# A change to a kernel

A Trainium2 kernel in Tile. Each change is traced through the code before it is run; then its result is given, and at the end why.

## The inputs

From the reference program:

~~~python
D_MODEL = 1024
BATCH = 1
SEQ = 512
DEPTH = 1
D_CONV = D_MODEL // 2
CONV_WIDTH = 31
GROUP_DIM = 64
N_HEADS = 8
N_KV_HEADS = 2
HEAD_DIM = 64
D_ATTN = N_HEADS * HEAD_DIM
D_KV = N_KV_HEADS * HEAD_DIM
WINDOW = 128
BLOCK = 128
D_IN = 2 * D_CONV + D_ATTN + 2 * D_KV
N_GROUPS = 4
EXPERTS_PER_GROUP = 8
N_EXPERTS = N_GROUPS * EXPERTS_PER_GROUP
TOP_K = 2
D_EXPERT = D_MODEL // 4
ALPHA = (2.0 * DEPTH) ** 0.25
BETA = (8.0 * DEPTH) ** -0.25
EPS = 1e-5
NEG_INF = -1e30
kernel_name = "hymba_conformer_swa_sink_hmoe_deepnorm_adaln"
_drawn_inputs = setup_inputs
def setup_inputs(seed: int = 0) -> dict:
    key = jax.random.key(seed)
    ks = jax.random.split(key, 32)
    L, D = DEPTH, D_MODEL
    nrm = lambda k, shp, s: jax.random.normal(k, shp, jnp.float32) * s
    col_scale = jnp.concatenate([
        jnp.full((2 * D_CONV,), BETA), jnp.ones((D_ATTN + D_KV,)), jnp.full((D_KV,), BETA)])
    return {
        "x": nrm(ks[0], (BATCH, SEQ, D), 1.0),
        "c": nrm(ks[1], (BATCH, D), 1.0),
        "w_ada": nrm(ks[2], (L, D, 6 * D), 0.5 * D ** -0.5),
        "b_ada": nrm(ks[3], (L, 6 * D), 0.02),
        "w_in": nrm(ks[4], (L, D, D_IN), D ** -0.5) * col_scale,
        "b_in": nrm(ks[5], (L, D_IN), 0.02),
        "conv_w": nrm(ks[6], (L, CONV_WIDTH, D_CONV), CONV_WIDTH ** -0.5),
        "conv_b": nrm(ks[7], (L, D_CONV), 0.02),
        "conv_ln_g": 1.0 + nrm(ks[8], (L, D_CONV), 0.02),
        "conv_ln_b": nrm(ks[9], (L, D_CONV), 0.02),
        "conv_out_g": 1.0 + nrm(ks[10], (L, D_CONV), 0.02),
        "sinks": nrm(ks[11], (L, N_HEADS), 0.5),
        "attn_out_g": 1.0 + nrm(ks[12], (L, D_ATTN), 0.02),
        "w_out": nrm(ks[13], (L, D_CONV + D_ATTN, D), (D_CONV + D_ATTN) ** -0.5 * BETA),
        "b_out": nrm(ks[14], (L, D), 0.02),
        "ln1_g": 1.0 + nrm(ks[15], (L, D), 0.02),
        "ln1_b": nrm(ks[16], (L, D), 0.02),
        "w_router_group": nrm(ks[17], (L, D, N_GROUPS), D ** -0.5),
        "b_router_group": nrm(ks[18], (L, N_GROUPS), 0.01),
        "w_router_expert": nrm(ks[19], (L, D, N_EXPERTS), D ** -0.5),
        "b_router_expert": nrm(ks[20], (L, N_EXPERTS), 0.01),
        "w_gate": nrm(ks[21], (L, N_EXPERTS, D, D_EXPERT), D ** -0.5 * BETA),
        "w_up": nrm(ks[22], (L, N_EXPERTS, D, D_EXPERT), D ** -0.5 * BETA),
        "w_down": nrm(ks[23], (L, N_EXPERTS, D_EXPERT, D), D_EXPERT ** -0.5 * BETA),
        "ln2_g": 1.0 + nrm(ks[24], (L, D), 0.02),
        "ln2_b": nrm(ks[25], (L, D), 0.02),
    }
def setup_inputs(seed=0):
    import zlib
    import numpy as np
    out = dict(_drawn_inputs(seed))
    spreads = {}
    factors = {'b_ada': 4.806,
     'b_in': 5.545,
     'conv_b': 7.882,
     'conv_ln_g': 8.0,
     'conv_ln_b': 8.0,
     'conv_out_g': 8.0,
     'sinks': 8.0,
     'attn_out_g': 8.0,
     'b_out': 8.0,
     'ln1_g': 2.848,
     'ln1_b': 2.85,
     'w_router_group': 4.556,
     'b_router_group': 8.0,
     'w_router_expert': 4.519,
     'b_router_expert': 8.0,
     'w_gate': 4.15,
     'w_up': 3.991,
     'w_down': 4.012,
     'ln2_g': 2.859,
     'ln2_b': 2.806}
    for name, (base, spread) in spreads.items():
        noise = np.random.default_rng([zlib.crc32(name.encode()), seed]).standard_normal(out[name].shape)
        drawn = base * np.exp(spread * noise) if base else spread * noise
        out[name] = __import__('jax').numpy.asarray(drawn.astype(out[name].dtype))
    for name, factor in factors.items():
        out[name] = (out[name] * factor).astype(out[name].dtype)
    return out
~~~

## The kernel

This version passes the check below. Parts that the changes do not touch are left out, as marked.

~~~python
from contextlib import ExitStack
import concourse.bass as bass
import concourse.tile as tile
from concourse import mybir
from concourse.masks import make_identity
from concourse._compat import with_exitstack
F32 = mybir.dt.float32
F32R = mybir.dt.float32r
BF = mybir.dt.bfloat16
I32 = mybir.dt.int32
U32 = mybir.dt.uint32
AF = mybir.ActivationFunctionType
ALU = mybir.AluOpType
ET = mybir.EngineType
AX = mybir.AxisListType
P = 128
SEQ = 512
D = 1024
NB = 4
KD = 8
NE = 32
FE = 256
DC = 512
TAPS = 31
ALPHA = 2.0 ** 0.25
EPS = 1e-5
BIGN = -1e30
NOSLOT = 4096.0
@with_exitstack
def hymba_block(ctx, tc, x, c, w_ada, b_ada, w_in, b_in, conv_w, conv_b, conv_ln_g, conv_ln_b,
# ... lines 31 to 37 left out
    def pool(name, bufs=1, **kw):
        return ctx.enter_context(tc.tile_pool(name=name, bufs=bufs, **kw))
# ... lines 40 to 44 left out
    ps = ps1.enter_context(tc.tile_pool(name="ps", bufs=1, space=bass.MemoryType.PSUM))
    mid = ExitStack()
    pm_ = mid.enter_context(tc.tile_pool(name="mid", bufs=1))
    p1 = ExitStack()
    ph = p1.enter_context(tc.tile_pool(name="ph", bufs=1, side="right"))
    pc1 = p1.enter_context(tc.tile_pool(name="cst1", bufs=1, side="right"))
    inp = ExitStack()
    pi = inp.enter_context(tc.tile_pool(name="inp", bufs=1, side="right"))
    def psA(name):
        return ps.tile([P, 512], F32, tag="A", name=name, bufs=4)
    def psB(name):
        return ps.tile([P, 512], F32, tag="B", name=name, bufs=2)
    def pstp(name):
        return ps.tile([P, 512], F32, tag="tp", name=name, bufs=2)
    def w4(name, dt=F32):
        return pr.tile([P, D], dt, tag="w4", name=name, bufs=4)
    def k2(name, dt=F32):
        return ph.tile([P, 512], dt, tag="k2", name=name, bufs=3)
    def bcast(ap, n):
        return bass.AP(tensor=ap.tensor, offset=ap.offset, ap=[[0, n]] + [list(a) for a in ap.ap])
    V, S, G = nc.vector, nc.scalar, nc.gpsimd
    class InOrder:
        def matmul(self, *a, **kw):
            return tc.keep_in_program_order(nc.tensor.matmul(*a, **kw))
        def transpose(self, *a, **kw):
            return tc.keep_in_program_order(nc.tensor.transpose(*a, **kw))
    T = InOrder()
    class Ring:
        def __init__(self, pl, n):
            self.pl, self.n, self.todo, self.out, self.end = pl, n, [], 0, 0
        def push(self, key, load):
            self.todo.append((key, load))
            self.pump()
        def pump(self):
            while self.todo and self.out < self.end + self.n:
                key, load = self.todo.pop(0)
                ck[key] = self.pl.tile([P, 2048], F32, tag="ck", name="ck_" + "_".join(map(str, key)))
                load(ck[key])
                self.out += 1
        def done(self, n=1):
            self.end += n
            self.pump()
    ck = {}
    RW, RS = Ring(ringW, NRW), Ring(ringS, NRS)
# ... lines 89 to 91 left out
    xacc = cst.tile([P, NB, D], F32, name="xacc")
# ... lines 93 to 97 left out
    def later_load(dst, src):
        small_loads.append((dst, src))
    def some(n):
        for _ in range(min(n, len(small_loads))):
            nc.sync.dma_start(*small_loads.pop(0))
    def stage_rows(key, src, n):
        r = nrow[0]
        rows[key] = r
        nrow[0] += n
        later_load(stg[r:r + n, :], src)
# ... lines 108 to 120 left out
    bm = pc1.tile([P, 2, 512], F32, tag="bm", name="bm")
# ... lines 122 to 124 left out
    sinkb = pc1.tile([P, 8], F32, name="sinkb")
    later_load(sinkb, bcast(sinks[0], P))
    brb = pc1.tile([P, 40], F32, name="brb")
# ... lines 128 to 130 left out
    wr = pc1.tile([P, KD, 40], F32, name="wr")
# ... lines 132 to 134 left out
    l1g = cst.tile([P, KD], F32, name="l1g")
    later_load(l1g, ln1_g[0].rearrange("(p k) -> p k", k=KD))
    l1b = cst.tile([P, KD], F32, name="l1b")
    later_load(l1b, ln1_b[0].rearrange("(p k) -> p k", k=KD))
    def load_ada0(i, h):
        def go(t):
            src = w_ada[4 * h * P:4 * (h + 1) * P, 0:2048].rearrange("(kk p) (v q n) -> p kk v q n", kk=4, v=2, q=4)
            tv = t.rearrange("p (kk v n) -> p kk v n", kk=4, v=2)
            for kk in range(4):
                nc.sync.dma_start(tv[:, kk], src[:, kk, :, i, :])
                if i and kk % 2:
                    some(1)
        return go
    def load_in(c0, c1=None):
        def go(t):
            tv = t.rearrange("p (k c) -> p k c", k=KD)
            if c1 is None:
                nc.sync.dma_start(tv, w_in[:, c0:c0 + 256].rearrange("(k p) c -> p k c", p=P))
            else:
                for s, c_ in enumerate((c0, c1)):
                    nc.sync.dma_start(tv[:, :, s * P:(s + 1) * P], w_in[:, c_:c_ + P].rearrange("(k p) c -> p k c", p=P))
        return go
    def load_ada(s, k):
        return lambda t: nc.sync.dma_start(t, w_ada[k * P:(k + 1) * P, s * 2048:(s + 1) * 2048])
    def load_quarter(i):
        cs = slice(i * 256, (i + 1) * 256)
        RS.push(("a0", i, 0), load_ada0(i, 0))
        nc.sync.dma_start(xacc[:, :, cs], x[:, cs].rearrange("(b p) n -> p b n", p=P))
        RS.push(("a0", i, 1), load_ada0(i, 1))
        for g in range(2):
            tv = ck["u", g].rearrange("p (k c) -> p k c", k=KD)[:, 2 * i:2 * i + 2, :]
            nc.sync.dma_start(tv, w_in[cs, g * DC:g * DC + 256].rearrange("(k p) c -> p k c", p=P))
    for g in range(2):
        RW.push(("u", g), lambda t: None)
    load_quarter(0)
    load_quarter(1)
    ident = cst.tile([P, P], F32, name="ident")
    make_identity(nc, ident)
    identb = pc1.tile([P, P], BF, name="identb")
    G.tensor_copy(identb, ident)
    sel = pc1.tile([P, 1], F32, name="sel")
    V.tensor_reduce(sel, ident[:, 0:P:32], axis=AX.X, op=ALU.add)
    bd = pc1.tile([P, P], F32, name="bd")
# ... lines 178 to 180 left out
    gsc = pc1.tile([P, 1], F32, name="gsc")
    V.memset(gsc, 1.0)
    V.memset(gsc[0:64, :], 1.0 / ALPHA)
    on512 = pc1.tile([P, P], F32, name="on512")
    V.memset(on512, 1.0 / DC)
    onesb = pc1.tile([P, P], BF, name="onesb")
    V.memset(onesb, 1.0)
    triu = pc1.tile([P, P], BF, name="triu")
    G.affine_select(out=triu, in_=onesb, pattern=[[1, P]], compare_op=ALU.is_gt, fill=0.0,
                    base=0, channel_multiplier=-1)
    maskf = k2("maskf")[:, 0:256]
    V.memset(maskf, 0.0)
    G.affine_select(out=maskf[:, 0:128], in_=maskf[:, 0:128], pattern=[[1, P]],
                    compare_op=ALU.is_gt, fill=BIGN, base=0, channel_multiplier=-1)
    G.affine_select(out=maskf[:, 128:256], in_=maskf[:, 128:256], pattern=[[-1, P]],
                    compare_op=ALU.is_ge, fill=BIGN, base=0, channel_multiplier=1)
    maskb = pc1.tile([P, 256], BF, name="maskb")
    G.tensor_copy(maskb, maskf)
    iota1 = cst.tile([P, 512], F32, name="iota1")
    G.iota(iota1, pattern=[[1, 512]], base=0, channel_multiplier=0, allow_small_or_imprecise_dtypes=True)
    iota0 = cst.tile([P, 32], F32, name="iota0")
    G.iota(iota0, pattern=[[1, 32]], base=0, channel_multiplier=0, allow_small_or_imprecise_dtypes=True)
    epst = cst.tile([P, 1], F32, name="epst")
    V.memset(epst, EPS)
    mhalf = cst.tile([P, 1], F32, name="mhalf")
    V.memset(mhalf, -0.5)
    s4 = pc1.tile([P, NB, 2, 4], F32, name="s4")
# ... lines 208 to 210 left out
    tp = pstp("tp_stc")
    T.transpose(tp[:, 0:24], stc, ident[0:24, 0:24])
    colc = pc1.tile([P, 24], F32, name="colc")
    V.tensor_copy(colc, tp[:, 0:24])
    sil = pc1.tile([P, KD], F32, name="sil")
    S.activation(sil, colc[:, 0:KD], AF.Sigmoid)
    V.tensor_mul(sil, sil, colc[:, 0:KD])
    crep = pc1.tile([P, KD, 32], F32, tag="crep", name="crep")
    V.tensor_copy(crep, sil[:, :, None].to_broadcast([P, KD, 32]))
    bsc1 = pc1.tile([P, KD], F32, name="bsc1")
    V.tensor_scalar(bsc1, colc[:, 16:24], 1.0, None, op0=ALU.add)
    col = pc1.tile([P, 64], F32, name="col")
    cw = pc1.tile([P, NB, 32], F32, name="cw")
    def C(key, i=0, n=1):
        r = rows[key] + i
        return col[:, r:r + n]
    def columns():
        tp = pstp("tp_stg")
        T.transpose(tp[:, 0:64], stg, ident[0:64, 0:64])
        V.tensor_copy(col, tp[:, 0:64])
        tp = pstp("tp_cw")
        for g in range(4):
            T.transpose(tp[:, g * 32:g * 32 + TAPS], cws[:, g * P:(g + 1) * P], ident[:TAPS, :TAPS])
        V.tensor_copy(cw[:, :, 0:TAPS], tp[:, :P].rearrange("p (g t) -> p g t", t=32)[:, :, 0:TAPS])
    xT = ph.tile([P, KD, SEQ], F32, tag="b16", name="xT", bufs=1)
    def x_t(k):
        tp = pstp("tp_x")
        for b in range(NB):
            T.transpose(tp[:, b * P:(b + 1) * P], xacc[:, b, k * P:(k + 1) * P], ident)
        (V.tensor_copy if k % 2 else S.copy)(xT[:, k, :], tp)
    def ada0(acc, i, h):
        t = ck["a0", i, h].rearrange("p (kk n) -> p kk n", kk=4)
        for j in range(4):
            T.matmul(acc[j * 32:(j + 1) * 32, :], crep[:, 4 * h + j, :], t[:, j, :], start=h == 0, stop=h == 1,
                     tile_position=(0, j * 32))
        RS.done()
    sh1 = pc1.tile([P, KD], F32, name="sh1")
    sc1 = pc1.tile([P, KD], F32, name="sc1")
    def finish0(acc, i):
        ms = pi.tile([P, 512], F32, tag="ms0", name="ms0")
        V.tensor_copy(ms[:, 0:256], acc[:, 0:256])
        S.copy(ms[:, 256:512], acc[:, 256:512])
        pc = pstp("pc0")[:, 0:4]
        for q in range(4):
            T.matmul(pc[:, q:q + 1], ms[:, q * P:(q + 1) * P], sel, start=True, stop=True)
        ks = slice(2 * i, 2 * i + 2)
        V.tensor_add(sc1[:, ks], pc[:, 2:4], bsc1[:, ks])
        V.tensor_add(sh1[:, ks], pc[:, 0:2], colc[:, 8 + 2 * i:10 + 2 * i])
    hh = pi.tile([P, KD, SEQ], F32R, name="hh")
    hl = pi.tile([P, KD, SEQ], F32R, name="hl")
    def h_hi(k):
        if k % 2:
            V.tensor_scalar(hh[:, k, :], xT[:, k, :], sc1[:, k:k + 1], sh1[:, k:k + 1], op0=ALU.mult, op1=ALU.add)
        else:
            S.activation(hh[:, k, :], xT[:, k, :], AF.Identity, bias=sh1[:, k:k + 1], scale=sc1[:, k:k + 1])
    def h_lo(k):
        V.tensor_scalar(xT[:, k, :], xT[:, k, :], sc1[:, k:k + 1], sh1[:, k:k + 1], op0=ALU.mult, op1=ALU.add)
        V.tensor_sub(hl[:, k, :], xT[:, k, :], hh[:, k, :].bitcast(F32))
    vp = pm_.tile([P, 4, 30 + SEQ], F32, name="vp")
    V.memset(vp[:, :, 0:30], 0.0)
    kT = pm_.tile([P, SEQ], F32, name="kT")
    vt = pm_.tile([P, NB, P], F32, name="vt")
    units = []
    def src_u(g, half):
        if g < 2:
            return lambda: [ck["u", half].rearrange("p (k c) -> p k c", k=KD)[:, :, g * P:(g + 1) * P]]
        return lambda: [ck["u", g].rearrange("p (k c) -> p k c", k=KD)[:, :, half * P:(half + 1) * P]]
    def src_q(j):
        return lambda: [ck["q", s].rearrange("p (k c) -> p k c", k=KD)[:, :, j * 64:(j + 1) * 64] for s in range(2)]
    def src_kv(half):
        return lambda: [ck["kv",].rearrange("p (k c) -> p k c", k=KD)[:, :, half * P:(half + 1) * P]]
    def split(u, a):
        srcs = units[u][1]()
        hi, lo = [pi.tile([P, 512], F32R, tag="w2", name=n, bufs=8).rearrange("p (k c) -> p k c", k=4)
# ... lines 285 to 294 left out
    def split4(u, i):
        src = units[u][1]()[0][:, 2 * i:2 * i + 2, :]
        t = pi.tile([P, 512], F32R, tag="w2", name="w4", bufs=8).rearrange("p (s k c) -> p s k c", s=2, k=2)
        S.activation(t[:, 0], src, AF.Copy)
        G.tensor_sub(t[:, 1], src, t[:, 0].bitcast(F32))
        return t[:, 0], t[:, 1]
    def mm4(acc, w, i, n):
        for k in range(2):
            T.matmul(acc, w[n == 1][:, k, :], (hh, hh, hl)[n][:, 2 * i + k, :], start=i == 0 and n == 0 and k == 0,
                     stop=i == 3 and n == 2 and k == 1)
    def mm(acc, w, a):
        hi, lo = w
        for i, (l, r) in enumerate(((hi, hh), (lo, hh), (hi, hl))):
            for k in range(4):
                T.matmul(acc, l[:, k, :], r[:, 4 * a + k, :], start=a == 0 and i == 0 and k == 0,
                         stop=a == 1 and i == 2 and k == 3)
    vtaps, ptaps = [], []
    def conv_groups(gs):
        yps = {}
        def v(g, j):
            if j == 0:
                V.tensor_scalar(y[:, g, :], vp[:, g, 0:SEQ], cw[:, g, 0:1], C("cb", g), op0=ALU.mult, op1=ALU.add)
            else:
                V.scalar_tensor_tensor(y[:, g, :], vp[:, g, j:j + SEQ], cw[:, g, j:j + 1], y[:, g, :],
                                       op0=ALU.mult, op1=ALU.add)
        def p(g, j):
            if j == 1:
                yps[g] = pm_.tile([P, SEQ], F32, tag="yp", name="yp", bufs=2)
                S.activation(yps[g], vp[:, g, j:j + SEQ], AF.Copy, scale=cw[:, g, j:j + 1])
                return
            t = pm_.tile([P, SEQ], F32, tag="yt", name="yt", bufs=2)
            S.activation(t, vp[:, g, j:j + SEQ], AF.Copy, scale=cw[:, g, j:j + 1])
            G.tensor_tensor(yps[g], yps[g], t, op=ALU.add)
        def m(g):
            G.tensor_tensor(y[:, g, :], y[:, g, :], yps[g], op=ALU.add)
        vs = [0] + list(range(NPT + 1, TAPS))
        vtaps.extend(lambda g=g, j=j: v(g, j) for j in vs for g in gs)
        ptaps.extend(lambda g=g, j=j: p(g, j) for j in range(1, NPT + 1) for g in gs)
        ptaps.extend(lambda g=g: m(g) for g in gs)
    def fill(nv, np_):
        for lst, n in ((vtaps, nv), (ptaps, np_)):
            for _ in range(min(n, len(lst))):
                lst.pop(0)()
    held = {}
    def post_ua(g, acc):
        held[g] = acc
    def post_ub(g, acc):
        sg = pm_.tile([P, 512], F32, tag="sg", name="sg", bufs=2)
        S.activation(sg, acc, AF.Sigmoid, bias=C("bu", 4 + g))
        V.scalar_tensor_tensor(vp[:, g, 30:], held[g], C("bu", g), sg, op0=ALU.add, op1=ALU.mult)
        if g % 2:
            conv_groups((g - 1, g))
        if g:
            RW.done(2 if g == 1 else 1)
    def post_q(j, acc):
        S.activation(qT[:, j, :], acc, AF.Identity, bias=C("bq", j))
        if j == 3:
            RW.done(2)
    def post_k(acc):
        S.activation(kT, acc, AF.Identity, bias=C("bkv", 0))
    def post_v(acc):
        vT = pm_.tile([P, 512], F32, tag="sg", name="vT", bufs=2)
        S.activation(vT, acc, AF.Identity, bias=C("bkv", 1))
        held["v"] = vT
        RW.done()
    def v_t():
        tp = pstp("tp_v")
        for b in range(NB):
            T.transpose(tp[:, b * P:(b + 1) * P], held["v"][:, b * P:(b + 1) * P], ident)
        V.tensor_copy(vt.rearrange("p b c -> p (b c)"), tp)
    for g in range(4):
        units.append((f"u{g}a", src_u(g, 0), lambda a, g=g: post_ua(g, a)))
        units.append((f"u{g}b", src_u(g, 1), lambda a, g=g: post_ub(g, a)))
    for j in range(4):
        units.append((f"q{j}", src_q(j), lambda a, j=j: post_q(j, a)))
    units.append(("k", src_kv(0), post_k))
    units.append(("v", src_kv(1), post_v))
    modd = dram.tile([2, 4, 512], F32, name="modd")
    flat = modd.rearrange("s j n -> s (j n)")
    def later():
        for s in (1, 2):
# ... lines 376 to 388 left out
            yield
            nc.sync.dma_start(modd[s - 1], ms[0:P:32, :])
            yield
    lat = later()
    def step(n):
        for _ in range(n):
            next(lat, None)
# ... lines 396 to 413 left out
    def modulated(i):
        finish0(accs0[i], i)
        for f in (h_hi, h_lo):
            for k in (2 * i, 2 * i + 1):
                f(k)
    def warm(n):
        T.matmul(pstp("warm")[:, 0:n], on512, bm[:, 0, 0:n], start=True, stop=True)
# ... lines 421 to 449 left out
    y = ph.tile([P, KD, SEQ], F32, tag="b16", name="y", bufs=1)
# ... lines 451 to 456 left out
    T = nc.tensor
    ctx.enter_context(tc.manual_schedule())
    for i, (u, a) in enumerate(half):
# ... lines 460 to 464 left out
        if i % 2 == 0:
            step(1)
        fill(VF[i], PF[i])
        if a:
            units[u][2](accs[u])
    inp.close()
    rws = ExitStack()
    pr0 = rws.enter_context(tc.tile_pool(name="rows0", bufs=1, side="right", reuse_waits="tile"))
    row = {}
    att = ExitStack()
    pa_ = att.enter_context(tc.tile_pool(name="att", bufs=1, side="right", reuse_waits="tile"))
    def load_wo(o):
        def go(t):
            tv = t.rearrange("p (k c) -> p k c", k=2)
            if o < 2:
                nc.sync.dma_start(tv, w_out[o * 256:(o + 1) * 256, :].rearrange("(k p) c -> p k c", p=P))
            else:
                wv = w_out[512:1024, :].rearrange("(s j c) n -> s c j n", s=2, j=4)
                for s in range(2):
                    nc.sync.dma_start(tv[s * 64:(s + 1) * 64], wv[s][:, 2 * (o - 2):2 * (o - 1), :])
        return go
    for o in range(4):
        RS.push(("wo", o), load_wo(o))
    yA = qT
    def exp_table():
        S.preload_act_table_set("natural_log_exp_and_others")
    def rstd(pm, nm, rt=None, bias=epst):
        if rt is None:
            rt = pa_.tile([P, 512], F32, tag="t2", name=nm, bufs=4)
        S.activation(rt, pm, AF.Ln, **({} if bias is None else {"bias": bias}))
        S.activation(rt, rt, AF.Exp, scale=-0.5)
        return rt
    sinkj = pc1.tile([P, 8], F32, name="sinkj")
    V.tensor_copy(sinkj.rearrange("p (h s j) -> p h s j", h=2, s=2), sinkb.rearrange("p (s h j) -> p h s j", s=2, h=2))
    st_ = {}
    def keys(b):
        k0 = 0 if b else 1
        return k0, slice((b - 1 + k0) * P, (b + 1) * P)
    def scores(b, h):
        k0, ks = keys(b)
        mb = maskb[:, None, k0 * P:].to_broadcast([P, 2, 256 - k0 * P])
        two = [psA("sc").rearrange("p (j n) -> p j n", j=2) for s in range(2)]
        for s in range(2):
            T.matmul(two[s][:, :, k0 * P:], identb, mb, start=True, stop=False, skip_group_check=True)
        for j in range(2):
            for s in range(2):
                r = slice(s * 64, (s + 1) * 64)
                T.matmul(two[s][:, j, k0 * P:], qT[r, 2 * h + j, b * P:(b + 1) * P], kT[r, ks],
                         start=False, stop=True, tile_position=(s * 64, 0), skip_group_check=True)
        st_[b, h] = two
    def maxima(b, h):
        k0 = keys(b)[0]
        if h == 0:
            st_[b, "ex"] = pa_.tile([P, 4, 2, 256], F32, tag="ex", name="ex", bufs=2)
            st_[b, "s"] = [pa_.tile([P, 8], F32, tag=n, name=n, bufs=2) for n in ("nm", "es", "rs")]
        nm, es, rs = st_[b, "s"]
        hs = slice(4 * h, 4 * h + 4)
        for s in range(2):
            V.tensor_reduce(nm[:, 4 * h + 2 * s:4 * h + 2 * s + 2], st_[b, h][s][:, :, k0 * P:], axis=AX.X, op=ALU.max)
        V.scalar_tensor_tensor(nm[:, hs], nm[:, hs], 0.125, sinkj[:, hs], op0=ALU.mult, op1=ALU.max)
        V.tensor_sub(es[:, hs], sinkj[:, hs], nm[:, hs])
        V.tensor_scalar(nm[:, hs], nm[:, hs], -1.0, None, op0=ALU.mult)
    def exponentials(b, h):
        k0 = keys(b)[0]
        nm, es, rs = st_[b, "s"]
        for s in range(2):
            for j in range(2):
                q = 4 * h + 2 * s + j
                S.activation(st_[b, "ex"][:, 2 * h + s, j, k0 * P:], st_[b, h][s][:, j, k0 * P:], AF.Exp,
                             bias=nm[:, q:q + 1], scale=0.125, accum_out=rs[:, q:q + 1])
        S.activation(es[:, 4 * h:4 * h + 4], es[:, 4 * h:4 * h + 4], AF.Exp)
    def denominators(b):
        nm, es, rs = st_[b, "s"]
        V.tensor_add(rs, rs, es)
        V.scalar_tensor_tensor(rs, rs, EPS, rs, op0=ALU.mult, op1=ALU.mult)
    def weights_t(b):
        k0 = keys(b)[0]
        ex = st_[b, "ex"]
        for kt in range(k0, 2):
            for s in range(2):
                tp = pstp("tp_p")
                for j in range(4):
                    T.transpose(tp[:, j * P:(j + 1) * P], ex[:, 2 * (j // 2) + s, j % 2, kt * P:(kt + 1) * P], ident)
                pT = pa_.tile([P, 512], F32, tag="pT", name="pT", bufs=4)
                (V.tensor_copy if s else S.copy)(pT, tp)
                st_[b, kt, s] = pT
    def values(b):
        k0 = keys(b)[0]
        po = psB("po")
        for kt in range(k0, 2):
            for s in range(2):
                T.matmul(po[s * 64:(s + 1) * 64, :], vt[:, b - 1 + kt, s * 64:(s + 1) * 64], st_[b, kt, s],
                         start=kt == k0, stop=kt == 1, tile_position=(0, s * 64))
        sq = pa_.tile([P, 512], F32, tag="t2", name="sqa", bufs=4) if b < NB - 1 else k2("sqa")
        S.activation(sq, po, AF.Square)
        st_[b, "o"] = po, sq
    def att_rms(b, rt=None):
        pm = pstp("pm")
        T.matmul(pm, bd, st_[b, "o"][1], start=True, stop=False, skip_group_check=True)
        den = st_[b, "s"][2]
        for j in range(4):
            for s in range(2):
                q = 4 * (j // 2) + 2 * s + j % 2
                T.matmul(pm[s * 64:(s + 1) * 64, j * P:(j + 1) * P], den[:, q:q + 1].to_broadcast([P, 64]), ident,
                         start=False, stop=j == 3, tile_position=(0, s * 64), skip_group_check=True)
        st_[b, "r"] = rstd(pm, "rta", rt, None)
    def att_out(b):
        po, rt = st_[b, "o"][0], st_[b, "r"]
        for j in range(4):
            js = slice(j * P, (j + 1) * P)
            V.scalar_tensor_tensor(yA[:, j, b * P:(b + 1) * P], po[:, js], C("ag", j), rt[:, js],
                                   op0=ALU.mult, op1=ALU.mult)
    cv = {}
    def conv_mean():
        cv["m"] = pstp("lnm")
        for g in range(4):
            T.matmul(cv["m"], on512, y[:, g, :], start=g == 0, stop=g == 3)
    def conv_centre():
        for g in range(4):
            V.tensor_sub(y[:, g, :], y[:, g, :], cv["m"])
            S.activation(vp[:, g, 0:512], y[:, g, :], AF.Square)
    def conv_var():
        pv = pstp("lnv")
        for g in range(4):
            T.matmul(pv, on512, vp[:, g, 0:512], start=g == 0, stop=g == 3)
        cv["r"] = rstd(pv, "rc")
    def conv_scale():
        for g in range(4):
            V.tensor_mul(y[:, g, :], y[:, g, :], cv["r"])
    def conv_silu():
        for g in range(4):
            S.activation(y[:, g, :], y[:, g, :], AF.Silu, bias=C("cbb", g), scale=C("cg", g))
    def conv_squares():
        for g in range(4):
            S.activation(vp[:, g, 0:512], y[:, g, :], AF.Square)
    def conv_rms():
        pms = []
        for g in range(4):
            pms.append(psA("rm"))
            T.matmul(pms[g], bd, vp[:, g, 0:512], start=True, stop=True)
        for g in range(4):
            rt = rstd(pms[g], "rtr")
            V.scalar_tensor_tensor(y[:, g, :], y[:, g, :], C("cog", g), rt, op0=ALU.mult, op1=ALU.mult)
    def half_block(t, nv=0, np_=0, first=(), then=()):
        for f in first:
            f()
        maxima(*divmod(t, 2))
        exponentials(*divmod(t, 2))
        for f in then:
            f()
        fill(nv, np_)
        step(1)
        if t < 6:
            scores(*divmod(t + 2, 2))
        step(1)
        if t % 2:
            denominators(t // 2)
    scores(0, 0)
    exp_table()
    scores(0, 1)
    step(1)
    half_block(0, 2, 2, (), (v_t,))
    row["g1"] = pr0.tile([P, D], F32, tag="rw", name="rg1")
    nc.sync.dma_start(row["g1"], bcast(flat[0, 0:1024], P))
    half_block(1, 3, 2)
    half_block(2, 3, 99, (lambda: weights_t(0),))
    half_block(3, 99, 0, (), (lambda: values(0),))
    half_block(4, 0, 0, (lambda: weights_t(1),), (lambda: att_rms(0),))
    step(99)
    half_block(5, 0, 0, (), (lambda: values(1), lambda: att_out(0), conv_mean))
    half_block(6, 0, 0, (lambda: weights_t(2),), (lambda: att_rms(1), conv_centre))
    half_block(7, 0, 0, (), (conv_var, lambda: values(2), lambda: att_out(1)))
    weights_t(3)
    conv_scale()
    att_rms(2)
    values(3)
    conv_silu()
    exp_table()
    att_out(2)
    conv_squares()
    conv_rms()
    row["bo"] = pc1.tile([P, D], F32, tag="bm", name="rbo")
    nc.sync.dma_start(row["bo"], bcast(b_out[0], P))
    for o in (2, 3, 0, 1):
        t = ck["wo", o].rearrange("p (k n) -> p k n", k=2)
        G.tensor_tensor(t, t, row["g1"][:, None, :].to_broadcast([P, 2, D]), op=ALU.mult)
    G.tensor_tensor(row["bo"], row["bo"], row["g1"], op=ALU.mult)
    for b in range(NB):
        G.tensor_tensor(xacc[:, b, :], xacc[:, b, :], row["bo"], op=ALU.add)
    row["lg"] = pr0.tile([P, D], F32, tag="rw", name="rlg")
    nc.sync.dma_start(row["lg"], bcast(ln1_g[0], P))
    S.activation(row["lg"], row["lg"], AF.Copy, scale=ALPHA)
    sh2 = cst.tile([P, KD], F32, name="sh2")
    sc2 = cst.tile([P, KD], F32, name="sc2")
    nc.sync.dma_start(sh2, flat[0, 1024:2048].rearrange("(p k) -> p k", k=KD))
    nc.sync.dma_start(sc2, flat[1, 0:1024].rearrange("(p k) -> p k", k=KD))
    Gc = cst.tile([P, KD], F32, name="Gc")
    Bc = cst.tile([P, KD], F32, name="Bc")
    csb = pc1.tile([P, 40], F32, name="csb")
# ... lines 664 to 671 left out
    rw2 = pc1.tile([1, 80], F32, name="rw2")
# ... lines 673 to 679 left out
    if "yc" in dbg:
        nc.sync.dma_start(dbg["yc"], y)
    mid.close()
    att.close()
    ringB = pool("ringB", NRB, reuse_waits="tile")
    pr = rws.enter_context(tc.tile_pool(name="rows", bufs=1, side="right", reuse_waits="tile"))
# ... lines 686 to 688 left out
    W = {}
    def echunk(name, dt=F32):
        t = seq[nck[0] % NR].tile([P, 2048], dt, tag="ck", name=name)
        nck[0] += 1
        return t
    def load_gu(e, a):
        t = echunk(f"gu{e}_{a}").rearrange("p (m k f) -> p m k f", m=2, k=4)
        for m, w in enumerate((w_gate, w_up)):
            nc.sync.dma_start(t[:, m], w[e].rearrange("(p k) f -> p k f", k=KD)[:, 4 * a:4 * a + 4, :])
        W[e, a] = t
    def load_dn(e, n=1):
        t = echunk(f"dn{e}").rearrange("p (k n) -> p k n", k=2)
        for i in range(n):
            fs = slice(i * D // n, (i + 1) * D // n)
            nc.sync.dma_start(t[:, :, fs], w_down[e].rearrange("(k p) n -> p k n", p=P)[:, :, fs])
        W[e, 2] = t
    def load_rows(srcs):
        t = echunk("rw").rearrange("p (a n) -> p a n", a=2)
        for i, src in enumerate(srcs):
            nc.sync.dma_start(t[:, i, :], bcast(src, P))
            rowc.append(t[:, i, :])
    def order(q):
        return range(4) if q else (3, 2, 1, 0)
    rowc = []
    loads = []
    for q in range(8):
        for e in [8 * j + q for j in order(q)]:
            loads += [lambda e=e, a=a: load_gu(e, a) for a in range(2)] + [lambda e=e: load_dn(e)]
    del loads[-6:]
    loads[-6:-6] = [lambda: load_rows([ln1_b[0]]), lambda: load_rows([ln2_g[0], ln2_b[0]])]
    loads += [lambda e=e, a=a: load_gu(e, a) for e in (23, 31) for a in range(2)]
    loads += [lambda: load_dn(23), lambda: load_dn(31, 2)]
    def emit_loads(upto):
        while loads and nck[0] < upto:
            loads.pop(0)()
    emit_loads(NR0 - 4)
    xhd = dram.tile([SEQ, D], F32, name="xhd")
    Aall = pc1.tile([P, NB, 32], BF, name="Aall")
    def small(nm, n, dt=F32):
        return pr.tile([P, n], dt, tag=f"s_{nm}{n}", name=nm, bufs=2 if nm in ("mv", "ve", "nmr", "st", "dd") else 1)
    sx = {}
    def oproj(b, hf, mids={}):
        if hf == 0:
            sx[b, "st"] = small("st", 12)
            sx[b, "xh"] = pr.tile([P, D], F32, name=f"xh{b}")
# ... lines 734 to 743 left out
    def moments(b):
        mv = small("mv", 2)
        V.bn_aggr(mv, sx[b, "st"])
        ve = small("ve", 1)
        V.tensor_scalar(ve, mv[:, 1:2], EPS / ALPHA ** 2, None, op0=ALU.add)
        rst = small(f"rst{b}", 1)
        G.tensor_tensor(rst, ve, mhalf, op=ALU.pow)
        nmr = small("nmr", 1)
        V.scalar_tensor_tensor(nmr, mv[:, 0:1], -1.0, rst, op0=ALU.mult, op1=ALU.mult)
        lgb = small(f"lgb{b}", 40)
        V.scalar_tensor_tensor(lgb, csb, nmr, brb, op0=ALU.mult, op1=ALU.add)
        sx[b, "n"] = rst, nmr, lgb
    def normal(b):
        xh = sx[b, "xh"]
        S.activation(xh, xh, AF.Identity, bias=sx[b, "n"][1], scale=sx[b, "n"][0])
        nc.sync.dma_start(xhd[b * P:(b + 1) * P, :], xh)
    def residual1(b):
        tv = xacc[:, b, :].rearrange("t (p k) -> t p k", k=KD)
        G.tensor_tensor(tv, sx[b, "xh"].rearrange("t (k p) -> t p k", p=P),
                        row["lg"].rearrange("t (p k) -> t p k", k=KD), op=ALU.mult)
    def transposed(b, hf):
        xh = sx[b, "xh"]
        if hf == 0:
            sx[b, "xhT"] = pr.tile([P, KD, P], F32, tag="xhT", name="xhT")
        tp = pstp("tp_h")
        for q in range(4):
            T.transpose(tp[:, q * P:(q + 1) * P], xh[:, (4 * hf + q) * P:(4 * hf + q + 1) * P], ident)
        S.copy(sx[b, "xhT"][:, 4 * hf:4 * hf + 4, :].rearrange("p k t -> p (k t)"), tp)
    def logits(b, ks=range(KD)):
        for k in ks:
            T.matmul(pls[:, b, :], sx[b, "xhT"][:, k, :], wr[:, k, :], start=k == 0, stop=k == KD - 1)
    rt_ = {}
    def choose(bs):
# ... lines 777 to 805 left out
        E = Eall[:, 2 * b0:2 * (b0 + n), :]
# ... lines 807 to 814 left out
    def exps(b):
        S.activation(rt_[b], rt_[b], AF.Exp)
    def rank(bs):
        for b in bs:
            T.matmul(prk[:, b, :], triu, Aall[:, b, :], start=True, stop=b == 0, skip_group_check=True)
            for bb in range(b):
                T.matmul(prk[:, b, :], onesb, Aall[:, bb, :], start=False, stop=bb == b - 1, skip_group_check=True)
    def first_slots(bs):
        n = len(bs)
        b0 = bs[0]
        E = Eall[:, 2 * b0:2 * (b0 + n), :]
# ... lines 826 to 830 left out
        R = R32[:, 2 * b0:2 * (b0 + n), :]
# ... lines 832 to 836 left out
    def slots0(bs):
        for b in bs:
            for k in range(2):
                c = 2 * b + k
                for j in range(4):
                    T.matmul(psl[j * 32:(j + 1) * 32, 0:8], R32[:, c, :], Ltok[:, c, 8 * j:8 * j + 8],
                             start=c == 0, stop=c == 7, tile_position=(0, j * 32), skip_group_check=True)
    def gates(bs):
# ... lines 845 to 848 left out
        V.tensor_reduce(gs, dd[:, :, 0:4], axis=AX.X, op=ALU.add)
        es = small("es", n)
        V.tensor_reduce(es, dd[:, :, 4:6], axis=AX.X, op=ALU.add)
        V.tensor_mul(es, es, gs)
        V.reciprocal(es, es)
        w2 = small("w2", 2 * n).rearrange("p (b k) -> p b k", k=2)
        V.tensor_mul(w2, dd[:, :, 4:6], es[:, :, None].to_broadcast([P, n, 2]))
        V.tensor_copy(s4[:, b0:b0 + n, :, 1].bitcast(F32R), w2)
        V.tensor_sub(s4[:, b0:b0 + n, :, 2], w2, s4[:, b0:b0 + n, :, 1])
    def tables(b):
        L = pr.tile([P, 2, 4, 32], F32R, tag="L", name="L", bufs=2)
# ... lines 860 to 864 left out
        def products():
            for k in range(2):
                c = 2 * b + k
                for j in range(4):
                    T.matmul(psl[j * 32:(j + 1) * 32, 8:24], R32[:, c, :], L[:, k, 1:3, 8 * j:8 * j + 8].bitcast(F32),
                             start=False, stop=c == 7, tile_position=(0, j * 32), skip_group_check=True)
                T.matmul(ptab, L[:, k].rearrange("p a e -> p (a e)"), Rs[k], start=c == 0, stop=c == 7,
                         skip_group_check=True)
        return products
    def first_rows(bs):
        n = len(bs)
        cs = slice(2 * bs[0], 2 * (bs[0] + n))
        if n > 2:
            first_rows(bs[:2])
            return first_rows(bs[2:])
        o2 = k2("o2")[:, 0:256 * n].rearrange("p (c j r) -> p c j r", j=4, r=32)
        V.tensor_tensor(o2, Eall[:, cs, :].rearrange("p c (j q) -> p c j q", q=8)[:, :, :, 0:1].to_broadcast([P, 2 * n, 4, 32]),
                        R32[:, cs, None, :].to_broadcast([P, 2 * n, 4, 32]), op=ALU.mult)
        ov = o2.rearrange("p (b k) j r -> p b k (j r)", k=2)
        V.tensor_add(OH[:, bs[0]:bs[0] + n, :], ov[:, :, 0, :], ov[:, :, 1, :])
    def gather0(b, ks=range(KD)):
        for k in ks:
            T.matmul(xg0[k // 4][:, (k % 4) * P:(k % 4 + 1) * P], sx[b, "xh"][:, k * P:(k + 1) * P], OH[:, b, :],
                     start=b == 0 and k % 4 == 0, stop=b == NB - 1, skip_group_check=True)
    rtt = pc1.tile([P, D], F32, tag="bm", name="rtt")
    OH = rtt[:, 0:512].rearrange("p (b s) -> p b s", b=NB)
    Eall = rtt[:, 512:768].rearrange("p (c e) -> p c e", e=32)
    R32 = rtt[:, 768:1024].rearrange("p (c e) -> p c e", e=32)
    Ltok = pc1.tile([P, KD, 32], F32, tag="crep", name="Ltok")
    rkall = pr.tile([P, 2 * NB], F32, name="rkall")
    oproj(0, 0)
    att_rms(3, k2("rta"))
    att_out(3)
    ptab = psB("ptab")
    psm = psB("psm")
# ... lines 900 to 902 left out
    psl = psA("psl")[:, 0:32]
    oproj(0, 1, {4: lambda: transposed(0, 0)})
    moments(0)
    done = {}
    def tabs(b):
        if b >= 0:
            slots0([b])
            done[b]()
    for b in range(1, NB):
        if b > 1:
            gates([b - 2])
            done[b - 2] = tables(b - 2)
        oproj(b, 0, {3: lambda: transposed(b - 1, 1), 6: lambda: (logits(b - 1), normal(b - 1), residual1(b - 1))})
        choose([b - 1])
        exps(b - 1)
        oproj(b, 1, {1: lambda: tabs(b - 2), 4: lambda: transposed(b, 0), 6: lambda: (
            rank([b - 1]), first_slots([b - 1]), first_rows([b - 1]), logits(b, range(4)) if b == NB - 1 else None)})
        moments(b)
# ... lines 921 to 937 left out
    xt0 = cst.tile([P, KD, P], F32, name="xt0")
# ... lines 939 to 948 left out
    cnt = cst.tile([P, 32], I32, name="cnt")
# ... lines 950 to 954 left out
    def gate_up0(ks):
        for k in ks:
            for j in range(4):
                T.matmul(gu0[j * 32:(j + 1) * 32, :], xt0[:, k, j * 32:(j + 1) * 32], W[8 * j, k // 4][:, :, k % 4, :],
                         start=k == 0, stop=k == KD - 1, tile_position=(0, j * 32))
    ENG = [ET.PE, ET.Activation, ET.DVE, ET.Pool]
    ns = {}
    def count(e, engines):
        return nc.values_load(cnt[0:1, e:e + 1], min_val=0, max_val=SEQ, engines=engines,
                              skip_runtime_bounds_check_because="counts of 512 tokens")
    def counts(q):
        if q < 8:
            ns[q] = [count(8 * j + q, ENG) for j in range(4)]
# ... lines 968 to 973 left out
    NS = 8 + 4 * 32
    tk = cst.tile([P, NS], F32, name="tk")
    gt = cst.tile([P, NS], F32, name="gt")
    tk2 = cst.tile([P, 64], F32, name="tk2")
    gt2 = cst.tile([P, 64], F32, name="gt2")
    idx = cst.tile([P, NS], I32, name="idx")
    def index(c0, c1):
        ixa = sxs[:, 528:528 + NS]
        V.tensor_scalar(ixa[:, c0:c1], tk[:, c0:c1], 0.0, NOSLOT, op0=ALU.is_equal, op1=ALU.mult)
        V.scalar_tensor_tensor(idx[:, c0:c1], tk[:, c0:c1], -1.0, ixa[:, c0:c1], op0=ALU.add, op1=ALU.add)
    rws.close()
    p1.close()
    mg = pool("mg", side="right", reuse_waits="tile")
    mo = pool("mo", side="right", reuse_waits="tile")
    xgb = mg.tile([P, D], F32, name="xgb")
    xgx = [mg.tile([P, D], F32, name=f"xgx{i}") for i in range(3)]
    for t in [xgb] + xgx:
        G.memset(t, 0.0)
    def gather(slot, t, r=P):
        G.indirect_dma_start(out=t[0:r], out_offset=None, in_=xhd,
                             in_offset=bass.IndirectOffsetOnAxis(ap=idx[0:r, slot:slot + 1], axis=0),
                             bounds_check=SEQ - 1, oob_is_err=False)
    tmp = mo.tile([P, 2, 512], F32, name="gs")
    sxs = mo.tile([P, D], F32, tag="xtx", name="sxs")
# ... lines 998 to 1023 left out
    a0 = mo.tile([P, FE], F32, tag="ab", name="ab")
    S.activation(a0, gu0[:, 0:FE], AF.Silu)
    V.tensor_mul(a0, a0, gu0[:, FE:2 * FE])
    if "xhd" in dbg:
        nc.sync.dma_start(dbg["xhd"], xhd)
        nc.sync.dma_start(dbg["x1d"].rearrange("(b p) n -> p b n", p=P), xacc)
        nc.sync.dma_start(dbg["tk"], tk)
        nc.sync.dma_start(dbg["gt"], gt)
        nc.sync.dma_start(dbg["cnt"], cnt)
    ps1.close()
    pe = pool("pe", space=bass.MemoryType.PSUM, reuse_waits="tile")
    def psR(name):
        return pe.tile([P, 512], F32, tag="r", name=name, bufs=7)
    g2r = mo.tile([P, D], F32, name="g2r")
    nc.sync.dma_start(g2r, bcast(flat[1, 1024:2048], P))
    ringC = pool("ringC", NRC, side="right", reuse_waits="tile")
    seq += [ringC] * NRC
    emit_loads(NR)
    sel2 = mo.tile([P, 64], F32, name="sel2")
    V.tensor_add(sel2, ident[:, 0:64], ident[:, 64:128])
    def to_xt(xg, nm="x", n=P):
        xt = xt0 if nm == "b" else mo.tile([P, D], F32, tag="xtx", name="xtx").rearrange("p (k n) -> p k n", k=KD)[:, :, 0:n]
# ... lines 1046 to 1058 left out
    def one_hot(tcol):
        oh = mo.tile([P, SEQ], F32R, tag="oh", name="oh", bufs=NOH)
        V.tensor_scalar(oh, iota1, 1.0, tcol, op0=ALU.add, op1=ALU.is_equal)
        return oh
    def fold(e, eng=G):
        eng.tensor_tensor(W[e, 2], W[e, 2], g2r[:, None, :].to_broadcast([P, 2, D]), op=ALU.mult)
    def scaled(pys, gate, g2=False):
        ys = []
        for n in range(2):
            yh = mo.tile([P, 512], F32R, tag="yh", name="yh", bufs=2)
            yl = mo.tile([P, 512], F32R, tag="yl", name="yl", bufs=2)
# ... lines 1070 to 1079 left out
    def add(pc, b, n):
        fs = slice(n * 512, (n + 1) * 512)
        V.tensor_add(xacc[:, b, fs], xacc[:, b, fs], pc)
    def combine(oh, ys):
        for n in range(2):
            pcs = [psR("pc") for b in range(NB)]
            for i in range(2):
                for b, pc in enumerate(pcs):
                    T.matmul(pc, oh[:, b * P:(b + 1) * P], ys[n][i], start=i == 0, stop=i == 1)
            for b, pc in enumerate(pcs):
                add(pc, b, n)
    def extra(slot, e, xt):
        at = mo.tile([P, 2, P], F32, tag="at", name="at", bufs=1)
        oh = one_hot(tk[:, slot:slot + 1])
        def a_t(a, k):
            tp = psR("tp_a")
            T.transpose(tp[:, 0:P], a, ident)
            V.tensor_copy(at[:, k, :], tp[:, 0:P])
        av = mo.tile([P, FE], F32, tag="ab", name="ax")
# ... lines 1099 to 1115 left out
    def extra64(slot, e, xt):
        at = mo.tile([P, 2, P], F32, tag="at", name="at", bufs=1)
        oh = one_hot(tk2[:, slot:slot + 1])
        def part(h):
            gp = psR("gp2")
            for k in range(4):
                for i in range(2):
                    T.matmul(gp[i * 64:(i + 1) * 64, 0:FE], xt[:, 2 * k + i, :],
                             W[e, k // 2][:, :, (2 * k + i) % 4, h * P:(h + 1) * P],
                             start=k == 0, stop=k == 3, tile_position=(0, i * 64))
            gs = mo.tile([P, FE], F32, tag="gs2", name="gs2", bufs=2)
            S.copy(gs, gp[:, 0:FE])
            return gs
        def act(h, gs):
            ag = psR("ag")
            for i in range(2):
                T.matmul(ag[:, i * 64:(i + 1) * 64], gs[:, i * P:(i + 1) * P], sel2, start=True, stop=True)
            a = av[:, h * 64:(h + 1) * 64]
            S.activation(a, ag[:, 0:64], AF.Silu)
            V.tensor_mul(at[:, h, 0:64], a, ag[:, 64:128])
        av = mo.tile([P, FE], F32, tag="ab", name="ax")
# ... lines 1137 to 1147 left out
    def fetch(i):
        if i >= len(places):
            return
        e = 8 * places[i][1] + places[i][0]
        n = count(e, [ET.Pool])
        with tc.If(n > 32):
            with tc.If(n > 96) as big:
                gather(8 + e, xgx[i % 3])
            with big.Else():
                gather(8 + e, xgx[i % 3], 64)
# ... lines 1158 to 1162 left out
        def block(b):
            xt = to_xt(buf)
            if b < 3:
                with tc.If(n > 32 + P * (b + 1)):
                    gather(8 + 32 * (b + 1) + e, buf)
            extra(8 + 32 * b + e, e, xt)
            if b < 3:
                with tc.If(n > 32 + P * (b + 1)):
                    blocks(b + 1)
        def blocks(b):
            if b > 1:
                return block(b)
            with tc.If(n > 96 + P * b) as big:
                block(b)
            with big.Else():
                extra64(32 * b + e, e, to_xt(buf, n=64))
# ... lines 1179 to 1181 left out
    def extras(q, js):
        for j in js:
            if q in FOLDED:
                fold(8 * j + q)
            more(q, j)
    def base(q, xt):
        es = [8 * j + q for j in range(4)]
        last = q == 7
        g2 = q not in FOLDED
        gu = pe.tile([P, 512], F32, name="gub") if q else gu0
        def gate_up(ks, js):
            for k in ks:
                for j in js:
                    T.matmul(gu[j * 32:(j + 1) * 32, :], xt[:, k, j * 32:(j + 1) * 32], W[es[j], k // 4][:, :, k % 4, :],
                             start=k == 0, stop=k == KD - 1, tile_position=(0, j * 32))
        def down(py, n, js):
            for k in range(2):
                for j in js:
                    T.matmul(py[j * 32:(j + 1) * 32, :], at[:, k, j * 32:(j + 1) * 32],
                             W[es[j], 2][:, k, n * 512:(n + 1) * 512], start=k == 0, stop=k == 1,
                             tile_position=(0, j * 32))
        if q == 0:
# ... lines 1204 to 1217 left out
        a = mo.tile([P, FE], F32, tag="ab", name="ab") if q else a0
# ... lines 1219 to 1230 left out
        at = mo.tile([P, 2, P], F32, name="atb")
        tp = psR("tp_a")
# ... lines 1233 to 1247 left out
    def residual(b, n):
        pc = psR("pc")
        T.matmul(pc, ident, xacc[:, b, n * 512:(n + 1) * 512], start=True, stop=False, skip_group_check=True)
        return pc
# ... lines 1252 to 1264 left out
    def f_small(nm, n):
        return mo.tile([P, n], F32, tag=nm, name=nm, bufs=2)
    def f_add(b, n):
        fs = slice(n * 512, (n + 1) * 512)
        G.tensor_tensor(xacc[:, b, fs], xacc[:, b, fs], rowc[2][:, fs], op=ALU.add)
        nc.sync.dma_start(out[b * P:(b + 1) * P, fs], xacc[:, b, fs])
    pcs = xt
    def total(b, n):
        T.matmul(pcs[b][n], oh[:, b * P:(b + 1) * P].bitcast(F32), ys[n], start=False, stop=True, skip_group_check=True)
# ... lines 1274 to 1279 left out
    for b in range(NB):
# ... lines 1281 to 1296 left out
            f_add(b - 1, 1)
        t = xacc[:, b, :]
        for n in range(2):
            fs = slice(n * 512, (n + 1) * 512)
            V.scalar_tensor_tensor(t[:, fs], pcs[b][n], mv[:, 0:1], rowc[1][:, fs], op0=ALU.subtract, op1=ALU.mult)
        if b < NB - 1:
            for n in range(2):
                fs = slice(n * 512, (n + 1) * 512)
                S.activation(t[:, fs], t[:, fs], AF.Copy, scale=rst)
        else:
            for n in range(2):
                fs = slice(n * 512, (n + 1) * 512)
                V.scalar_tensor_tensor(t[:, fs], t[:, fs], rst, rowc[2][:, fs], op0=ALU.mult, op1=ALU.add)
                nc.sync.dma_start(out[b * P:(b + 1) * P, fs], t[:, fs])
TCK = dict(schedule_with_timeline_sim=True)
NPT = 13
VF = (4,) * 18 + (0, 0)
PF = (2, 3) * 8 + (2, 2, 2, 1)
NRW = 3
WARM = (512, 256, 512)
NRS = 5
NRB = 7
NRC = 2
NOH = 2
FOLDED = range(2, 7)
XTA = 4
_INS = ['x', 'c', 'w_ada', 'b_ada', 'w_in', 'b_in', 'conv_w', 'conv_b', 'conv_ln_g', 'conv_ln_b',
        'conv_out_g', 'sinks', 'attn_out_g', 'w_out', 'b_out', 'ln1_g', 'ln1_b', 'w_router_group',
        'b_router_group', 'w_router_expert', 'b_router_expert', 'w_gate', 'w_up', 'w_down', 'ln2_g', 'ln2_b']
_OUTS = [((1, 512, 1024), 'float32')]
def kernel(**inputs):
    import numpy as _np
    import concourse.bacc as _bacc
# ... lines 1330 to 1332 left out
    for name in _INS:
        a = _np.ascontiguousarray(inputs[name])
        arrays[f"in_{name}_dram"] = a
        args.append(nc.dram_tensor(f"in_{name}_dram", a.shape, mybir.dt.from_np(a.dtype), kind="ExternalInput").ap())
    for i, (shape, dtype) in enumerate(_OUTS):
        dt = mybir.dt.from_np(_np.dtype(dtype))
        args.append(nc.dram_tensor(f"out_{i}_dram", shape, dt, kind="ExternalOutput").ap())
# ... lines 1340 to 1344 left out
~~~

## The check

Each version is built for the chip and then run in the instruction-level simulator with its race detector on. The run must end, and the outputs must be finite and agree with the reference within bounds. A version can fail by a data race, a semaphore race, a deadlock, NaN or inf, wrong values, a read of memory that it has not written, or a refusal by the build. The simulator fills memory that was never written with NaN and refuses most reads of bytes that still belong to an earlier tile. Tile gives a tile its slot at its first write; tiles of one tag take their slots in the order in which the code first writes them, while other ready work may be reordered; a deadlock over slots is found when the kernel is built.

## Change 1, to the kernel above

~~~diff
--- before.py
+++ after.py
@@ -516,7 +516,7 @@
         k0 = keys(b)[0]
         if h == 0:
             st_[b, "ex"] = pa_.tile([P, 4, 2, 256], F32, tag="ex", name="ex", bufs=2)
-            st_[b, "s"] = [pa_.tile([P, 8], F32, tag=n, name=n, bufs=2) for n in ("nm", "es", "rs")]
+            st_[b, "s"] = [pa_.tile([P, 8], F32, tag=n, name=n, bufs=3) for n in ("nm", "es", "rs")]
         nm, es, rs = st_[b, "s"]
         hs = slice(4 * h, 4 * h + 4)
         for s in range(2):
@@ -605,40 +605,38 @@
         for g in range(4):
             rt = rstd(pms[g], "rtr")
             V.scalar_tensor_tensor(y[:, g, :], y[:, g, :], C("cog", g), rt, op0=ALU.mult, op1=ALU.mult)
-    def half_block(t, nv=0, np_=0, first=(), then=()):
-        for f in first:
-            f()
+    def scores_maxima(t):
+        scores(*divmod(t, 2))
         maxima(*divmod(t, 2))
+    scores_maxima(0)
+    exp_table()
+    scores_maxima(1)
+    step(1)
+    v_t()
+    side = [
+        lambda: fill(2, 1),
+        lambda: (denominators(0), fill(2, 1)),
+        lambda: (weights_t(0), fill(99, 1)),
+        lambda: (values(0), fill(0, 99), denominators(1)),
+        lambda: (weights_t(1), att_rms(0)),
+        lambda: (step(99), values(1), att_out(0), denominators(2), conv_mean()),
+        lambda: (weights_t(2), att_rms(1), conv_centre()),
+        lambda: (values(2), att_out(1), conv_var(), denominators(3)),
+    ]
+    for t in range(8):
         exponentials(*divmod(t, 2))
-        for f in then:
-            f()
-        fill(nv, np_)
-        step(1)
+        side[t]()
+        step(2)
         if t < 6:
-            scores(*divmod(t + 2, 2))
-        step(1)
-        if t % 2:
-            denominators(t // 2)
-    scores(0, 0)
-    exp_table()
-    scores(0, 1)
-    step(1)
-    half_block(0, 2, 2, (), (v_t,))
-    row["g1"] = pr0.tile([P, D], F32, tag="rw", name="rg1")
-    nc.sync.dma_start(row["g1"], bcast(flat[0, 0:1024], P))
-    half_block(1, 3, 2)
-    half_block(2, 3, 99, (lambda: weights_t(0),))
-    half_block(3, 99, 0, (), (lambda: values(0),))
-    half_block(4, 0, 0, (lambda: weights_t(1),), (lambda: att_rms(0),))
-    step(99)
-    half_block(5, 0, 0, (), (lambda: values(1), lambda: att_out(0), conv_mean))
-    half_block(6, 0, 0, (lambda: weights_t(2),), (lambda: att_rms(1), conv_centre))
-    half_block(7, 0, 0, (), (conv_var, lambda: values(2), lambda: att_out(1)))
+            scores_maxima(t + 2)
+        if t == 0:
+            row["g1"] = pr0.tile([P, D], F32, tag="rw", name="rg1")
+            nc.sync.dma_start(row["g1"], bcast(flat[0, 0:1024], P))
     weights_t(3)
+    att_rms(2)
     conv_scale()
-    att_rms(2)
+    conv_silu()
     values(3)
-    conv_silu()
     exp_table()
     att_out(2)
     conv_squares()
@@ -1309,9 +1307,9 @@
                 V.scalar_tensor_tensor(t[:, fs], t[:, fs], rst, rowc[2][:, fs], op0=ALU.mult, op1=ALU.add)
                 nc.sync.dma_start(out[b * P:(b + 1) * P, fs], t[:, fs])
 TCK = dict(schedule_with_timeline_sim=True)
-NPT = 13
+NPT = 12
 VF = (4,) * 18 + (0, 0)
-PF = (2, 3) * 8 + (2, 2, 2, 1)
+PF = (2, 3) * 8 + (2, 1, 1, 0)
 NRW = 3
 WARM = (512, 256, 512)
 NRS = 5
~~~

### Trace

1. Hunks in order.
- Hunk 1: tags "nm", "es", "rs" in `pa_` go from bufs=2 to 3, [P,8] F32 each.
- Hunk 2: `half_block` gives way to `scores_maxima` and a `side` list. The maxima move two half-blocks ahead, `v_t` moves before the loop and the `fill` counts change. The tags touched include "A" (4 banks), "B" (2), "tp" (2), "ex" (2), "pT" (4), "t2" (4), "rw", "sg", "yp" and "yt". The tail becomes `weights_t(3), att_rms(2), conv_scale, conv_silu, values(3)`.
- Hunk 3: NPT goes from 13 to 12, and the PF tail from (2,2,2,1) to (2,1,1,0).

2. Tap counts in the passing code, as a check on the method.
- Each `conv_groups` call adds `vs = [0] + range(NPT+1, 31)` for two groups: 18×2 = 36 vtaps. It adds 13×2+2 = 28 ptaps. Totals are 72 and 56.
- VF and PF have 20 entries, but there are 14 units. With two halves each that would be 28 trips.
- `mm4`/`split4` and four "A" banks handle the first units by quarters. `half` then covers units 4..13, which is 20 trips. The building of `half` is left out; this reading matches the tuple length.
- VF sums to 72, so vtaps must exist from trip 0, with `post_ub(1)` already called.
- `post_ub(3)` is unit 7. It runs at i=7, after that trip's `fill`.
- Old vtaps: trips 0..7 take 32 of 36, and trips 8..17 take 40. All 72 are gone.
- Old ptaps: PF sums to 47, leaving 9. The attention part takes 2, 2, then 99.

3. The new counts.
- `vs` has 1+18 = 19 entries, so 38 per pair and 76 in total. ptaps are 12×2+2 = 26 per pair, 52 in total.
- Taps covered: 0 and 13..30 on the vector side, 1..12 on the scalar/GpSimd side. That is 31, each once.
- vtaps: 72 go in the main loop and 4 remain, namely j=29 and j=30 for groups 2 and 3. `side[0]` takes 2 and `side[1]` takes 2. The 99 in `side[2]` finds the list empty.
- ptaps: PF sums to 40+4 = 44, and trips 0..7 take 20 ≤ 26, so no trip starves. 8 remain: j=10, 11, 12 for groups 2 and 3, then m(2), m(3). `side[0..2]` take one each and `side[3]` takes the last five.
- Both lists are empty before `conv_mean()` in `side[5]`.

4. Can `m(g)` come before the j=0 tap, which overwrites `y[:, g, :]`?
- Pair 0: m(0), m(1) are ptaps 25 and 26. Cumulative PF is 25 after i=9 and 27 after i=10. The j=0 taps were issued at i=0.
- Pair 1: v(2,0) and v(3,0) are vtaps 39 and 40, issued at i=9. m(2), m(3) come in `side[3]`.
- "yp" has bufs=2. p(2,1) is ptap 27, after m(0) and m(1) have read their slots, so every release precedes the new first write.

5. Tag "A", where each `scores` call takes two of four banks.
- scores(0,0) and scores(0,1) fill all four banks.
- At t=0, `exponentials(0,0)` is the last reader of the first pair, and then `scores_maxima(2)` takes that pair.
- At t=3, `exponentials(1,1)` runs and then scores(2,1) follows.
- At t=5, scores(3,1) follows `exponentials(2,1)`.
- Every reuse is issued after the last reader of the old tile.
- Any PSUM use by `later` is left out. Its steps still fall at the same rate: 1, then 2 per trip, both before `scores` now.

6. Tag "ex" (bufs=2) is created in `maxima(b,0)`, which now comes earlier, but a slot is given at the first write.
- ex0 is first written at t=0, ex1 at t=2, ex2 at t=4 and ex3 at t=6.
- ex2 needs ex0 released: `weights_t(0)` is in `side[2]`, earlier.
- ex3 needs ex1 released: `weights_t(1)` is in `side[4]`, earlier.
- Reads: `weights_t(b)` at t=2b+2 follows both exponentials of block b.

7. Statistics tags with three slots.
- nm and es for block b are first written in `maxima(b,0)`: pre-loop, then after t=0, t=2 and t=4.
- nm3 needs nm0, last read by `exponentials(0,1)` at t=1.
- es3 needs es0, last read by `denominators(0)` in `side[1]`.
- rs is first written by `accum_out` at t=0, 2, 4, 6. rs3 needs rs0, last read by `att_rms(0)` in `side[4]`.
- `denominators(b)` sits in `side[2b+1]`, after `exponentials(b,1)` has filled columns 4..7. It is called once per block and precedes `att_rms(b)`.
- Growth is three small tiles, so no space sum is needed.

8. Tags "pT" and "B".
- pT: `weights_t(0)` takes 2 slots (k0=1), released by `values(0)` at t=3. `weights_t(1)` takes 4 at t=4, and `values(1)` reads them at t=5. The same holds at t=6/7 and in the tail.
- po0 is written at t=3 and po1 at t=5.
- po2 at t=7 needs po0, read last by `att_out(0)` in `side[5]`.
- po3 needs po1, read by `att_out(1)` in `side[7]`. Two banks suffice.

9. Tag "t2" (4 slots), in order of first write.
- t=3: sqa0 is written, live 1.
- t=4: sqa0 is read, and rta0 is written.
- t=5: sqa1 is written, and `att_out(0)` frees rta0.
- t=6: rta1 is written, and sqa1 is freed.
- t=7: sqa2 is written, `att_out(1)` frees rta1, and rc is written.
- Tail: rta2 is written with sqa2 and rc live, which makes three. `conv_scale` frees rc, and `att_out(2)` frees rta2 before the four "rtr".
- sqa3 uses `k2`. The count never exceeds four.

10. Tag "tp" (2 banks). `lnm` is written at the end of `side[5]` and held until `conv_centre` in `side[6]`.
- In between, `weights_t(2)` cycles four tiles and `att_rms(1)` one through the other bank.
- Each such tile is released by a copy or an Ln issued right after it, and none of them depends on `conv_centre`. The wait chain closes without a cycle.
- `lnv` is freed by its `rstd` in `side[7]`.
- `v_t` reads `held["v"]`, set by `post_v` in the main loop, and writes `vt` before `values(0)`.

11. The moved read: `nc.sync.dma_start(row["g1"], bcast(flat[0, 0:1024], P))`. Who writes `modd[0]` first?
- The writer is `nc.sync.dma_start(modd[s - 1], ms[0:P:32, :])` inside `later`.
- Old code: 10 steps in the main loop, `step(1)`, then two `step(1)` in `half_block(0)`, for 13 steps before the load.
- New code: 10, `step(1)`, and `step(2)` at t=0 before the `if t == 0` branch, also 13.
- The body of `later` is partly left out. An equal step count places the generator at the same yield, so the store keeps its position ahead of the load.
- `step(99)` moves from after t=4 into `side[5]`, still ahead of the reads of `flat[1]`.

12. Activation order.
- `conv_silu` now precedes the Square of `values(3)`, and `exp_table()` still precedes the Ln of `conv_rms`.
- The Trainium skill, "ScalarE: Activation LUTs", warns that a function missing from the active set gives wrong values silently. It adds that a compiler pass places a load before every activation that needs one.
- The Ln/Exp of `att_rms(2)` come before Silu in both orders.
- In the reordered tail no operand changes engine or memory.

13. Aliasing `yA = qT`.
- `att_out(b)` overwrites the columns of block b.
- `att_out(0)` and `att_out(1)` run at t=5 and t=7. Their scores were issued by t=1.
- scores(3,1) at t=5 reads columns 384..511, which are disjoint.

14. Weighing. No slot cycle, unwritten read or dropped tap was found. The riskiest moved access is the load of `row["g1"]` from `flat[0]`, closed by `step(2)` standing before `if t == 0`. Next is the long hold of `lnm`, with unseen PSUM use in `later` as the residual risk. The forecast is a pass.

Verdict before the run: it passes the check (chance of passing: 82 in 100).

### Result

The version passed the check.

## Why change 1 passed

A near version deadlocked:

~~~text
DeadlockException: Deadlock detected!
Tile rs_1363 (needed by I-1410, InstActivation from kernel.py::533) is waiting for a slot of tag 'rs' (without tag= or offset=, a tile's tag is its name) of pool 'att' (bufs=2); all of that tag's slots are held by rs_1205, rs_1271.
Tile tp_p_1429 (needed by I-1430, InstMatmult from kernel.py::547) is waiting for a slot of tag 'tp' of pool 'ps' (bufs=2); all of that tag's slots are held by tp_p_1415, tp_p_1422.
If the tiles on a line above must be live at the same time, raise bufs= for their tag or give some of them another tag.
  line 1338, in kernel: with tile.TileContext(nc, **TCK) as tc:
~~~

From that version to this one:

~~~diff
--- before.py
+++ after.py
@@ -517,5 +517,5 @@
         if h == 0:
             st_[b, "ex"] = pa_.tile([P, 4, 2, 256], F32, tag="ex", name="ex", bufs=2)
-            st_[b, "s"] = [pa_.tile([P, 8], F32, tag=n, name=n, bufs=2) for n in ("nm", "es", "rs")]
+            st_[b, "s"] = [pa_.tile([P, 8], F32, tag=n, name=n, bufs=3) for n in ("nm", "es", "rs")]
         nm, es, rs = st_[b, "s"]
         hs = slice(4 * h, 4 * h + 4)
~~~

The tightest place is tag "rs". Block 2's tile is first written by `accum_out=rs[:, q:q + 1]` in `exponentials(2,0)` at t=4. Block 0's tile is last read by the matmuls of `att_rms(0)`, which `side[4]` issues afterwards, behind `weights_t(1)`.

With two slots this forms a cycle. The Exp waits for block 0's slot. The `S.copy` into `pT` stands behind that Exp on ScalarE, and the `V.tensor_copy` writes the next tile of the same tag. Both "tp" banks therefore stay held, and `att_rms(0)` never gets through.

The near version's message fits: rs_1363, needed by I-1410, waits on rs_1205 and rs_1271 (likely blocks 2, 0 and 1), and tp_p_1429 waits on tp_p_1415 and tp_p_1422.

The deciding rule comes from the check and the message: a tile takes its slot at its first write, and tiles live together need that many `bufs`. With `bufs=3`, block 2 takes a free slot. Block 3's write at t=6 needs block 0's slot, released in `side[4]`.

The original kernel survived with `bufs=2` because `half_block(4, ...)` issued `weights_t(1)` ahead of the exponentials, so no copy stood behind the waiting Exp. The near deadlock is found at build and gives no program. The passing version on a chip: not run.

The trace in hindsight. The forecast was right. Step 7 decided it: with three slots "rs3 needs rs0", read last in `side[4]`, before the write at t=6. It did not note that block 2's write at t=4 precedes that read, which, with `weights_t(1)` now issued behind that Exp, makes the third slot necessary, and step 14 ranked `row["g1"]` and `lnm` as the riskiest places instead. Step 9 holds one false count: "rta2 is written with sqa2 and rc live, which makes three". The first matmul of `att_rms(2)` is the last reader of sqa2 and comes before the Ln that writes rta2, so only rc is live beside rta2, which makes two; the bound of four still holds. Steps 2 to 4 rested on an inferred layout of `half`, and steps 5 and 11 on the partly left-out `later`. The pass settles those doubts for the simulator only.

To carry over. When a reordering under `tc.manual_schedule()` puts a slot-taking write ahead of work on the same engine, list for each tag the first write of a tile against the last reads of the tiles that hold the tag's slots at that point. If all of those reads are issued later, check whether they depend on anything queued behind the waiting write.
